# A change to a kernel

A Trainium2 kernel in raw Bass. Each change is traced through the code before it is run; then its result is given, and at the end why.

## The inputs

From the reference program:

~~~python
D_MODEL = 2048
BATCH = 1
SEQ = 256
DEPTH = 2
MIX_WIDTH = D_MODEL
A_HEAD_DIM = 64
A_WIDTH = 3 * D_MODEL // 8
A_Q_HEADS = A_WIDTH // A_HEAD_DIM
A_KV_HEADS = A_Q_HEADS // 3
A_GROUP = A_Q_HEADS // A_KV_HEADS
A_KV_WIDTH = A_KV_HEADS * A_HEAD_DIM
WINDOW = 128
ATTN_BLOCK = 128
ROPE_THETA = 500000.0
ROT_DIM = A_HEAD_DIM // 4
B_WIDTH = D_MODEL // 4
B_CONV_WIDTH = 31
C_HEAD_DIM = 128
C_HEADS = (MIX_WIDTH - A_WIDTH - B_WIDTH) // C_HEAD_DIM
C_WIDTH = C_HEADS * C_HEAD_DIM
C_CONV_WIDTH = 4
CHUNK = 64
EPS = 1e-6
MAX_POS_OFFSET = 4096
COL_SPLITS = (A_WIDTH, A_KV_WIDTH, A_KV_WIDTH, A_WIDTH,
              2 * B_WIDTH, B_WIDTH,
              3 * C_WIDTH, C_HEADS, C_HEADS, C_WIDTH)
IN_COLS = sum(COL_SPLITS)
HEAD_V = 128
N_HEADS_TOTAL = D_MODEL // HEAD_V
DIFF_HEADS = N_HEADS_TOTAL // 2
GLA_HEADS = N_HEADS_TOTAL // 4
RET_HEADS = N_HEADS_TOTAL - DIFF_HEADS - GLA_HEADS
DIFF_QK = HEAD_V // 2
GLA_DK = HEAD_V // 2
GLA_DV = HEAD_V
GLA_TAU = 16.0
def setup_inputs(seed=0):
    out = dict(first_inputs(seed))
    for name, value in second_inputs(seed + 1).items():
        if name != "x":
            out[name + "_2"] = value
    return out
def setup_inputs(seed=0):
    import zlib
    import numpy as np
    out = dict(_drawn_inputs(seed))
    spreads = {}
    factors = {'q_norm_w': 8.0,
     'k_norm_w': 8.0,
     'sinks': 18.779,
     'b_conv_b': 3.23,
     'b_ln_w': 6.011,
     'b_ln_b': 6.714,
     'b_pw_b': 3.665,
     'c_onorm_w': 3.172,
     'gla_gate_b_2': 4.125,
     'head_gain_2': 3.266,
     'ln2_g_2': 3.252,
     'conv_b_2': 3.287,
     'final_g_2': 8.457}
    for name, (base, spread) in spreads.items():
        noise = np.random.default_rng([zlib.crc32(name.encode()), seed]).standard_normal(out[name].shape)
        drawn = base * np.exp(spread * noise) if base else spread * noise
        out[name] = __import__('jax').numpy.asarray(drawn.astype(out[name].dtype))
    for name, factor in factors.items():
        out[name] = (out[name] * factor).astype(out[name].dtype)
    return out
~~~

## The kernel

This version passes the check below. Parts that the changes do not touch are left out, as marked.

~~~python
from contextlib import ExitStack
import math
import numpy as np
import concourse.bass as bass
from concourse import mybir
F32 = mybir.dt.float32
F32R = mybir.dt.float32r
I32 = mybir.dt.int32
ACT = mybir.ActivationFunctionType
ALU = mybir.AluOpType
AX = mybir.AxisListType
MUL, ADD, SUB, MAX, MIN, GE = ALU.mult, ALU.add, ALU.subtract, ALU.max, ALU.min, ALU.is_ge
D, T, IN1, IN2, DFF = 2048, 256, 6668, 6176, 5632
# ... lines 14 to 64 left out
    def at(self, name):
        return self.sem, self.place[name]
# ... lines 67 to 71 left out
    def at(self, n):
        return self.sem, n + 1
# ... lines 74 to 90 left out
    def product(ch, beg=0, end=None):
# ... lines 92 to 131 left out
        for name, _ in C1CH:
# ... lines 133 to 143 left out
        for name, _ in C2CH:
# ... lines 145 to 198 left out
    def add(phase, l, name, mat, segs, kts, row0=0, order=None):
# ... lines 200 to 226 left out
def program(nc, a, out):
    with ExitStack() as ctx:
        def sb(name, shape, dt=F32):
# ... lines 230 to 236 left out
        T, A, V, G, Y = nc.tensor, nc.scalar, nc.vector, nc.gpsimd, nc.sync
# ... lines 238 to 245 left out
        SM = sb("SM", [128, 768])
# ... lines 247 to 253 left out
        PS = ctx.enter_context(nc.psum_tensor("PS", [128, 8, 512], F32))
# ... lines 255 to 281 left out
        def bank(b, n=512):
            return PS[:, b, 0:n]
# ... lines 284 to 309 left out
        pw_in, lower_in, c2_in, gate_in, c3_in, bias_in = [sem(n + "_in") for n in ("pw", "lower", "c2", "gate", "c3", "bias")]
# ... lines 311 to 322 left out
        ea, ep, ed = [], [], []
        for name, _ in C1CH:
            if name in ("qa0", "qa1"):
                ea += [name + ".0", name + ".1"]
            elif name != "ba":
                ea += ([name + ".v0", name + ".v1"] if name == "va" else []) + [name + ".sc0", name + ".sc1"]
                ep += [name + ".tr"]
                n = 4 if name in conv4 else 2
                if name in conv4 + conv2:
                    ea += [f"{name}.k{c}" for c in range(n)] + [name + ".th"]
                    ed += [f"{name}.d{d}{c}" for d in (1, 2, 3) for c in range(n)] + [name + ".si"]
                    if n == 2:
                        ea += [name + ".zt"]
                        ed += [name + ".zg"]
                else:
                    ea += [name + (".cp" if name == "uba" else ".th")]
                    ed += [] if name == "uba" else [name + ".g"]
        e_act, e_pe, e_dve = steps("leave1_act", per_layer(ea)), steps("leave1_pe", per_layer(ep)), steps("leave1_dve", per_layer(ed))
# ... lines 341 to 368 left out
        i_pool = steps("base_pool", per_layer(["zero"] + [f"{n}{j}" for j in range(1, 31) for n in ("mul", "add")] + ["one"]))
        b_act = steps("b_act", per_layer(["id0", "id1", "id2", "id3", "sq", "vln", "vrs", "af0", "af1", "af2", "af3", "th",
                                          "pb0", "pb1", "pb2", "pb3"]))
        b_pe = steps("b_pe", per_layer(["mean", "var", "pw0", "pw1"]))
        b_dve = steps("b_dve", per_layer([f"t{j}_{c}" for j in range(30) for c in R4] + ["mu", "cen", "nrm", "si", "out"]))
        items = [(t, h0) for t in (1, 0) for h0 in range(0, 12, 2)]
        aa_, ap, ad = ["sq0", "sq1", "ln", "rs"], [f"qt{c}" for c in range(5)], ["ss0", "ss1", "qn0", "qn1"]
# ... lines 376 to 390 stand in the diff
        ad += ["gate0", "gate1"]
        a_act, a_pe, a_dve = steps("a_act", per_layer(aa_)), steps("a_pe", per_layer(ap)), steps("a_dve", per_layer(ad))
        fa, fp, fd = [], [], []
        for name, _ in C2CH:
            if name in ("gv", "rv", "dv0", "dv1"):
                fa += [name + ".0", name + ".1"]
            elif name != "ga":
                fa += [name + ".sc0", name + ".sc1"]
                fp += [name + ".tr"]
# ... lines 400 to 410 left out
        ga_ += ["gh0", "gs0", "gh1", "gs1", "gl0", "gr0", "gl1", "gr1"]
        gd += ["gn0", "gg00", "gg01", "gn1", "gg10", "gg11"]
        g_act, g_pe, g_dve = steps("gla_act", per_layer(ga_)), steps("gla_pe", per_layer(gp)), steps("gla_dve", per_layer(gd))
# ... lines 414 to 418 left out
        for t in range(PLACES):
            h, k = divmod(t, 4)
            dp += [f"tr{h - 2}"] if k == 0 and 2 <= h < 10 else []
            dp += [f"s{h}x", f"s{h}"] if k == 0 and h < 8 else []
            dp += [f"{n}{p}" for p in R4 for n, at in (("pv", PVAT[p]), ("om", OMAT[p])) if t == at]
            da += [f"ex{h}{k - 2}{i}" for i in R2] if h < 8 and k in (2, 3) else []
            da += [f"pt{h - 2}"] if k == 1 and 2 <= h < 10 else []
            da += [n + str(p) for p in R4 for two_, at in ((("oh", "os"), PVAT[p] + 1), (("ol", "or"), OMAT[p] + 1)) if t == at for n in two_]
            dd += [f"{n}" for p in R4 if t == ONAT[p] for n in (f"on{p}", f"og{p}0", f"og{p}1")]
            dd += [f"{n}{h}{k - 1}" for n in ("sb", "mx", "mn")] if h < 8 and k in (1, 2) else []
            dd += [f"{n}{h - 1}{q}" for q in R2 for n in ("rc", "rl", "pa", "pb")] if k == 0 and 1 <= h < 9 else []
        d_act, d_pe, d_dve = steps("diff_act", per_layer(da)), steps("diff_pe", per_layer(dp)), steps("diff_dve", per_layer(dd))
# ... lines 431 to 441 left out
        f_pe = steps("up_pe", [f"{l}.{c}.tr" for l in LL for c in ups])
# ... lines 443 to 502 left out
        XT, LX = ar(7680, 6, 128), ar(8448, 6, 128)
# ... lines 504 to 507 left out
        QK, QT, SQT = ar(12288, 2, 1024), ar(14336, 10, 256), ar(14336, 2, 1024)
        PW = ar(4608, 4, 512)
        RT = [ar(16384 + 128 * i, 128).rearrange("p (h d) -> p h d", d=8) for i in R4]
        SBUFS = [ar(12288 + 512 * i, 512) for i in R4]
# ... lines 512 to 525 left out
        AM = [SM[:, 240 + 8 * i:242 + 8 * i] for i in R4]
        AES = [SM[:, 242 + 8 * i:244 + 8 * i] for i in R4]
        ARS = [SM[:, 244 + 8 * i:246 + 8 * i] for i in R4]
# ... lines 529 to 534 left out
        SPZ = [ar(9216 + 1024 * k, 1024) for k in R4]
        AT, MB, BI = ar(9216, 4, 768), ar(13568, 896), ar(4096, 8, 384)
# ... lines 537 to 552 left out
        RS = [[SM[:, 164 + 16 * i + 8 * q:166 + 16 * i + 8 * q] for q in R2] for i in R2]
# ... lines 554 to 595 left out
        before = {1: chunks["1o", 0, 3], 2: chunks["1o", 1, 3], 3: chunks["2o", 0, 3], 4: chunks["up", 0, 21], 5: chunks["2o", 1, 3]}
        prm_parts, at = [[], []], 0
# ... lines 598 to 609 left out
        def pe_program():
            e = Engine()
            def tr(o, i, n=128):
                return T.transpose(o, i, ident[0:n, 0:n])
            def mm(o, lhs, rhs, start=True, stop=True):
                return T.matmul(o, lhs, rhs, start=start, stop=stop, skip_group_check=True)
# ... lines 616 to 752 left out
                def m(s):
                    return f"{l}.{s}"
# ... lines 755 to 788 left out
            def mixer_c(l):
                def m(s):
                    return f"{l}.{s}"
# ... lines 792 to 800 left out
                for g in R3:
                    if g == 2:
                        T.wait_ge(*c_dve.at(m("xg")))
                    for p in R4:
                        hh, t = pair_of(g, p)
# ... lines 806 to 823 left out
                for g in R3:
                    T.wait_ge(*c_act.at(m("nln2")))
                    for p in R4:
                        hh, t = pair_of(g, p)
# ... lines 828 to 830 left out
                for g in R3:
# ... lines 832 to 836 left out
                    for p in R4:
                        hh, t = pair_of(g, p)
# ... lines 839 to 842 left out
                    for p in R4:
                        hh, t = pair_of(g, p)
# ... lines 845 to 847 left out
                for g in R3:
                    T.wait_ge(*c_dve.at(m(("it1", "lt2", "it2")[g])))
                    for p in R2:
                        hh = 2 * g + p
# ... lines 852 to 895 left out
                for g in R3:
                    T.wait_ge(*c_dve.at(m("iv62")))
                    T.wait_ge(*e_dve.at(f"{l}.qkv4.si"))
                    for p in R4:
                        hh, t = pair_of(g, p)
# ... lines 901 to 915 left out
                for hh in range(6):
                    ins = mm(head(5 if hh < 4 else 6, hh % 4), TTM[:, 2 * hh + 1, :], RV[:, 2 * hh + 1, :])
# ... lines 918 to 921 left out
                for g in range(4):
                    if g > 0:
                        T.wait_ge(*c_act.at(m(f"hs{g - 1}")))
                        mm(bank(3 + g), ONES[:, :], OSQ[(g - 1) % 2]).then_inc(*c_pe(m(f"hm{g - 1}")))
                    if g < 3:
                        for p in R2:
                            hh = 2 * g + p
                            mm(head(4 + g, 2 * p), UU[:, 2 * hh, :], DT[:, 2 * hh, :])
                            mm(head(4 + g, 2 * p + 1), UU[:, 2 * hh, :], XT[:, hh, :], True, False)
                            ins = mm(head(4 + g, 2 * p + 1), UU[:, 2 * hh + 1, :], DT[:, 2 * hh + 1, :], False, True)
# ... lines 932 to 934 left out
            def mixer_a(l):
                def m(s):
                    return f"{l}.{s}"
                yield from e.until("qa0", "qa1")
                for _ in range(11):
                    yield
                for c2 in range(5):
                    T.wait_ge(*a_dve.at(m("rope_f1")))
                    if c2 > 0:
                        T.wait_ge(*a_act.at(m(f"qc{c2 - 1}")))
                    elif l > 0:
                        T.wait_ge(*b_act.at(f"{l - 1}.pb3"))
                    for e_ in R2:
                        c = 2 * c2 + e_
                        for t in R2:
                            o = slice(256 * e_ + 128 * t, 256 * e_ + 128 * t + 128)
                            if c < 8:
                                ins = tr(PS[:, 7, o], QK[:, t, 128 * c:128 * c + 128])
# ... lines 953 to 956 left out
                    ins.then_inc(*a_pe(m(f"qt{c2}")))
                    yield
                e.flags.add("qt")
                yield from e.until("c")
                T.wait_ge(*a_act.at(m("qc4")))
                T.wait_ge(*c_act.at(m("hl2")))
                for i in range(15):
                    if i == 3:
                        yield from e.until("va")
# ... lines 966 to 981 stand in the diff
                        t, h0 = items[i - 2]
                        W = 128 + 128 * t
                        T.wait_ge(*a_dve.at(m(f"nm{i - 2}")))
                        if i > 2:
                            T.wait_ge(*a_act.at(m(f"tc{i - 3}")))
                        for e_ in R2:
                            for k in range(1 + t):
                                o = W * e_ + 128 * k
                                ins = tr(PS[:, 6, o:o + 128], SBUFS[(i - 2) % 4][:, o:o + 128])
                        ins.then_inc(*a_pe(m(f"tr{i - 2}")))
                    if 0 <= i - 3 < 12:
                        t, h0 = items[i - 3]
                        W = 128 + 128 * t
                        T.wait_ge(*a_act.at(m(f"tc{i - 3}")))
                        T.wait_ge(*e_act.at(f"{l}.va.v1"))
                        if i > 3:
                            T.wait_ge(*a_dve.at(m(f"gt{i - 4}")))
                        for e_ in R2:
                            hh = h0 + e_
                            kv = hh // 3
                            base = 64 * (hh % 2)
                            for k in range(1 + t):
                                o = W * e_ + 128 * k
                                ins = mm(PS[base:base + 64, 7, 0:128], VV[:, k, 64 * kv:64 * kv + 64],
                                         SBUFS[(i - 3) % 4][:, o:o + 128], k == 0, k == t)
                        ins.then_inc(*a_pe(m(f"pv{i - 3}")))
# ... lines 1008 to 1013 left out
            def gla(l):
                def m(s):
                    return f"{l}.{s}"
                yield from e.until("ga")
                T.wait_ge(*n_act.at(f"2.{l}.out1"))
                for d in R2:
                    for t in R2:
                        o = 256 * d + 128 * t
                        ins = tr(PS[0:16, 4, o:o + 128], GA[:, t, 16 * d:16 * d + 16])
# ... lines 1023 to 1031 left out
                for _ in range(8):
# ... lines 1033 to 1061 left out
                for g in R2:
                    for e_ in R2:
                        hd = 2 * g + e_
                        for jt in R2:
                            ins = mm(PS[:, 4 + g, 256 * e_:256 * e_ + 256], GV[:, jt, 128 * hd:128 * hd + 128],
                                     AT[:, 2 * e_ + g, 256 * jt:256 * jt + 256], jt == 0, jt == 1)
                    ins.then_inc(*g_pe(m(f"go{g}")))
                yield
                yield from e.until("gr")
                for g in R2:
                    T.wait_ge(*g_act.at(m(f"gs{g}")))
                    mm(bank(4 + g), ONES[:, :], GSQ[g]).then_inc(*g_pe(m(f"gm{g}")))
                yield
                e.flags.add("gla")
            def diff(l):
# ... lines 1077 to 1083 stand in the diff
                    if t in PVAT:
                        yield from e.until(f"dv{PVAT.index(t) // 2}")
# ... lines 1086 to 1093 stand in the diff
                                ins = tr(PS[:, 4, o:o + 128], SC[h % 2][:, q, 128 * j:128 * j + 128])
                        ins.then_inc(*d_pe(m(f"tr{h - 2}")))
                    if k == 0 and h < 8:
                        T.wait_ge(*s_act.at(f"{l}.dk{h // 4}.cp"))
                        if h > 0:
                            T.wait_ge(*d_dve.at(m(f"sb{h - 1}1")))
                        for q in R2:
                            for i in R2:
# ... lines 1102 to 1105 left out
                    for p in R4:
                        if t == PVAT[p]:
                            T.wait_ge(*d_act.at(m(f"pt{2 * p + 1}")))
                            if p > 0:
                                T.wait_ge(*d_act.at(m(f"ol{p - 1}")))
# ... lines 1111 to 1116 left out
                            ins.then_inc(*d_pe(m(f"pv{p}")))
                        elif t == OMAT[p]:
                            T.wait_ge(*d_act.at(m(f"os{p}")))
                            mm(bank(5), ONES[:, :], PT[p % 2][:, 1, :]).then_inc(*d_pe(m(f"om{p}")))
# ... lines 1121 to 1123 left out
            def ret(l):
                def m(s):
                    return f"{l}.{s}"
                yield from e.until("gla")
                for _ in range(7):
# ... lines 1129 to 1133 left out
                for g in R2:
                    mm(bank(6 + g), RO, flat(RQK[:, 2 * g:2 * g + 2, :])).then_inc(*r_pe(m(f"rot{g}")))
                yield
                for g in R2:
                    T.wait_ge(*(r_dve.at(m("ro1")) if g == 0 else r_act.at(m("ol0"))))
                    for e_ in R2:
                        hd = 2 * g + e_
                        base, c = 64 * (hd % 2), hd // 2
                        for jt in R2:
                            ins = mm(PS[:, 6 + e_, 256 * jt:256 * jt + 256], RQK[base:base + 64, 2 + c, 128 * jt:128 * jt + 128],
                                     RQK[base:base + 64, c, :])
                        ins.then_inc(*r_pe(m(f"sc{g}{e_}")))
# ... lines 1146 to 1157 left out
                    mm(bank(7), ONES[:, :], RSQ).then_inc(*r_pe(m(f"om{g}")))
# ... lines 1159 to 1180 left out
        def act_program():
# ... lines 1182 to 1201 left out
            def prepare(r, c):
# ... lines 1203 to 1214 left out
                for t in R2:
                    if r + c + t > 0:
                        A.wait_ge(*p_sq.at(8 * r + 2 * c + t - 1))
                    act(JUNK, X[:, t, 512 * c:512 * c + 512], ACT.Square, accum_out=SS[:, t, c:c + 1]).then_inc(*p_sq())
# ... lines 1219 to 1222 left out
                if c == 3:
# ... lines 1224 to 1226 left out
                    act(RSTD, RSTD, ACT.Ln, bias=EPS, scale=1.0 / D).then_inc(*p_rs())
                    A.wait_ge(*p_rs.at(2 * r))
                    act(RSTD, RSTD, ACT.Exp, scale=-0.5).then_inc(*p_rs())
                if r == 6:
                    if c == 3:
                        for q in R4:
# ... lines 1233 to 1236 left out
                            act(XN[:, 0, o], XN[:, 0, o], ACT.Copy, scale=RSTD[:, 0:1]).then_inc(*n_act2())
# ... lines 1238 to 1240 left out
                for q in R2:
# ... lines 1242 to 1245 left out
                    act(Ah[:, k0:k0 + 2, :], GT[:, k0:k0 + 2, :], ACT.Copy).then_inc(*p_hi())
                e.flags.add(f"h{r}{c}")
            def set_up():
                for _ in range(11):
# ... lines 1250 to 1255 left out
                A.wait_ge(*u_dve.at("ab"))
# ... lines 1257 to 1261 left out
            def scaled(dst, ch, sems, names, o=0, n=512):
                A.wait_ge(*w_used.at(ch.end))
                A.wait_ge(*p_rs.at(2 * round_of(ch) + 1))
                for t in R2:
                    act(dst[:, t, 0:n], PS[:, 2 * (ch.index % 2) + t, o:o + n], ACT.Copy, scale=RSTD[:, t:t + 1]).then_inc(*sems(names[t]))
            def leave_narrow(ch, n, dst):
# ... lines 1268 to 1270 left out
                act(NARROW[0:n, 0:256], PS[0:n, 2 * s, 0:256], ACT.Copy).then_inc(*n_act(key + ".copy"))
                yield
                yield
                A.wait_ge(*n_pe.at(key))
                for t in R2:
                    act(dst[:, t, 0:n], PS[:, 2 * s + t, 256:256 + n], ACT.Copy, scale=RSTD[:, t:t + 1]).then_inc(*n_act(f"{key}.out{t}"))
                e.flags.add(ch.name)
# ... lines 1278 to 1284 stand in the diff
                    A.wait_ge(*p_lo.at(8 * l + 7))
                    act(flat(GT[:, 10:12, :]), prow(s)[:, 512:1024], ACT.Tanh, scale=0.5).then_inc(*e_act(k + ".zt"))
            def leave_first(ch):
                l, n, s = ch.l, ch.name, ch.index % 2
                k = f"{l}.{n}"
                if n == "ba":
                    return (yield from leave_narrow(ch, 12, BA))
                if n in ("qa0", "qa1"):
# ... lines 1293 to 1300 left out
                turned = [x for x, _ in C1CH if x not in ("ba", "qa0", "qa1")]
# ... lines 1302 to 1305 left out
                elif was == "ubg":
                    A.wait_ge(*e_dve.at(f"{l}.ubg.g"))
                elif was:
                    A.wait_ge(*e_pe.at(f"{l}.{was}.tr"))
# ... lines 1310 to 1314 left out
                A.wait_ge(*e_pe.at(k + ".tr"))
                if n in conv4 + conv2:
# ... lines 1317 to 1319 left out
                    for c in range(w):
                        act(Q[:, q0 + c, :], ptile(s, c), ACT.Copy, scale=P(("ccw", l), 54 + q0 + c)).then_inc(*e_act(f"{k}.k{c}"))
                    e.gens.append(tanh_conv(ch, q0, w))
                    yield
                elif n == "uba":
                    act(flat(HB), prow(s), ACT.Copy).then_inc(*e_act(k + ".cp"))
                elif n == "ubg":
# ... lines 1327 to 1332 left out
            def leave_second(ch):
# ... lines 1334 to 1344 left out
                if at:
                    A.wait_ge(*s_pe.at(f"{l}.{turned[at - 1]}.tr"))
# ... lines 1347 to 1349 left out
                A.wait_ge(*s_pe.at(k + ".tr"))
                if n == "gqk":
                    act(GQ, prow(s)[:, 0:512], ACT.Copy, scale=0.125).then_inc(*s_act(k + ".q"))
                    for d in R2:
                        act(QKE[d][:, 1, :], prow(s)[:, 512:1024], ACT.Copy).then_inc(*s_act(f"{k}.k{d}"))
# ... lines 1355 to 1379 left out
                def m(s):
                    return f"{l}.{s}"
# ... lines 1382 to 1419 left out
            def mixer_c(l):
                def m(s):
                    return f"{l}.{s}"
# ... lines 1423 to 1455 left out
                for r in range(6):
                    if r < 5:
                        squares(r + 1)
                    if r % 2:
                        p, b0 = r // 2, 5 if r == 3 else 4
                        A.wait_ge(*c_pe.at(m(f"nsum{r}")))
                        act(NS2[p], PS[:, b0:b0 + 2, :].rearrange("p b n -> p (b n)"), ACT.Ln, bias=EPS).then_inc(*c_act(m(f"nln{p}")))
                        A.wait_ge(*c_act.at(m(f"nln{p}")))
                        act(NS2[p], NS2[p], ACT.Exp, scale=-0.5).then_inc(*c_act(m(f"nrs{p}")))
# ... lines 1465 to 1468 left out
                for g in R3:
                    A.wait_ge(*c_pe.at(m(f"ta{g}")))
                    act(flat(TM[:, 4 * g:4 * g + 4, :]), bank(4 + g), ACT.Copy).then_inc(*c_act(m(f"tm{g}")))
                yield
                for g in R3:
                    A.wait_ge(*c_pe.at(m(f"ia5{g}")))
                    act(flat(AA[:, 4 * g:4 * g + 4, :]), bank(4 + g), ACT.Copy).then_inc(*c_act(m(f"aa5{g}")))
                yield
                yield
                for g in R3:
                    A.wait_ge(*c_pe.at(m(f"tb{g}")))
                    act(flat(TTM[:, 4 * g:4 * g + 4, :]), bank(4 + g), ACT.Copy).then_inc(*c_act(m(f"ttm{g}")))
                yield
                for g in R3:
                    A.wait_ge(*c_pe.at(m(f"ia6{g}")))
                    act(AA[64:128, 4 * g:4 * g + 4, 0:64], PS[64:128, 4 + g, 0:256].rearrange("p (a b) -> p a b", b=64),
                        ACT.Copy).then_inc(*c_act(m(f"aa6{g}")))
                yield
                yield
                yield from e.until("qkv3", "qkv4")
                yield
                yield
                for t, step in ((0, "u0"), (1, "u1")):
                    A.wait_ge(*c_pe.at(m(step)))
                    act(U4[:, 0:4, t, :], by128(bank(4 + t)), ACT.Copy).then_inc(*c_act(m(f"ua{t}")))
                    act(U4[:, 4:6, t, :], by128(bank(5 + t, 256)), ACT.Copy).then_inc(*c_act(m(f"ub{t}")))
# ... lines 1495 to 1498 left out
                for g in range(4):
                    if g > 0:
                        A.wait_ge(*c_pe.at(m(f"hm{g - 1}")))
                        act(OSQ[(g - 1) % 2], bank(3 + g), ACT.Ln, bias=EPS, scale=1.0 / 128).then_inc(*c_act(m(f"hl{g - 1}")))
                        A.wait_ge(*c_act.at(m(f"hl{g - 1}")))
                        act(OSQ[(g - 1) % 2], OSQ[(g - 1) % 2], ACT.Exp, scale=-0.5).then_inc(*c_act(m(f"hr{g - 1}")))
                    if g < 3:
# ... lines 1506 to 1508 left out
                        act(OB[g % 2], bank(4 + g), ACT.Copy).then_inc(*c_act(m(f"ho{g}")))
# ... lines 1510 to 1513 left out
            def mixer_a(l):
                def m(s):
                    return f"{l}.{s}"
                yield from e.until("qa0", "qa1")
                A.wait_ge(*e_act.at(m("qa1.1")))
                for t in R2:
                    act(SQT[:, t, :], QK[:, t, :], ACT.Square).then_inc(*a_act(m(f"sq{t}")))
                yield
                yield
                A.wait_ge(*a_dve.at(m("ss1")))
                act(KSS, KSS, ACT.Ln, bias=EPS, scale=1.0 / 64).then_inc(*a_act(m("ln")))
                A.wait_ge(*a_act.at(m("ln")))
                act(KSS, KSS, ACT.Exp, scale=-0.5).then_inc(*a_act(m("rs")))
                for _ in range(9):
                    yield
                for c2 in range(5):
                    A.wait_ge(*a_pe.at(m(f"qt{c2}")))
                    act(flat(QT[:, 2 * c2:2 * c2 + 2, :]), bank(7), ACT.Copy).then_inc(*a_act(m(f"qc{c2}")))
                    yield
                e.flags.add("qt")
                yield from e.until("c")
# ... lines 1535 to 1555 stand in the diff
                yield from e.until("va.z", "za0")
                yield
                e.flags.add("a")
            def gla(l):
                def m(s):
                    return f"{l}.{s}"
                A.wait_ge(*g_dve.at(m("l3")))
                act(LM, LM, ACT.Exp).then_inc(*g_act(m("le")))
# ... lines 1564 to 1567 left out
                z, x, u, _ = SPZ
                A.wait_ge(*g_pe.at(m("z1")))
                act(x, PS[:, 5:7, :].rearrange("p b n -> p (b n)"), ACT.Abs).then_inc(*g_act(m("za")))
                A.wait_ge(*g_act.at(m("za")))
                act(x, x, ACT.Exp, scale=-1.0).then_inc(*g_act(m("ze")))
# ... lines 1573 to 1575 left out
                act(x, u, ACT.Ln).then_inc(*g_act(m("zl")))
                yield
                A.wait_ge(*g_act.at(m("zl")))
                act(u, x, ACT.Exp, scale=-1.0).then_inc(*g_act(m("zi")))
                for _ in range(5):
                    yield
                A.wait_ge(*g_dve.at(m("sum6")))
                act(SUMS, SUMS, ACT.Exp).then_inc(*g_act(m("dec")))
# ... lines 1584 to 1590 left out
                for g in R2:
                    A.wait_ge(*g_pe.at(m(f"go{g}")))
                    act(GO[g], bank(4 + g), ACT.Copy).then_inc(*g_act(m(f"gh{g}")))
                    A.wait_ge(*g_act.at(m(f"gh{g}")))
                    act(GSQ[g], GO[g], ACT.Square).then_inc(*g_act(m(f"gs{g}")))
                yield
                yield from e.until("gr")
                for g in R2:
                    A.wait_ge(*g_pe.at(m(f"gm{g}")))
                    act(GSQ[g], bank(4 + g), ACT.Ln, bias=EPS, scale=1.0 / 128).then_inc(*g_act(m(f"gl{g}")))
                    A.wait_ge(*g_act.at(m(f"gl{g}")))
                    act(GSQ[g], GSQ[g], ACT.Exp, scale=-0.5).then_inc(*g_act(m(f"gr{g}")))
                yield
                e.flags.add("gla")
            def diff(l):
                def m(s):
                    return f"{l}.{s}"
                yield from e.until("gla", "dq0", "dk0")
                for t in range(PLACES):
# ... lines 1610 to 1614 left out
                    if h < 8 and k in (2, 3):
                        q = k - 2
                        s3 = two(SC[h % 2][:, q, :])
                        A.wait_ge(*d_dve.at(m(f"mn{h}{q}")))
                        for i in R2:
                            act(s3[:, i, :], s3[:, i, :], ACT.Exp, bias=MX[h % 2][q][:, i:i + 1],
                                accum_out=RS[h % 2][q][:, i:i + 1]).then_inc(*d_act(m(f"ex{h}{q}{i}")))
                    if k == 1 and 2 <= h < 10:
                        A.wait_ge(*d_pe.at(m(f"tr{h - 2}")))
                        if h >= 6 and h % 2 == 0:
                            A.wait_ge(*d_dve.at(m(f"og{h // 2 - 3}1")))
                        act(PT[(h - 2) // 2 % 2][:, h % 2, :], bank(4), ACT.Copy).then_inc(*d_act(m(f"pt{h - 2}")))
                    for p in R4:
                        o, sq = PT[p % 2][:, 0, :], PT[p % 2][:, 1, :]
                        if t == PVAT[p] + 1:
                            A.wait_ge(*d_pe.at(m(f"pv{p}")))
# ... lines 1631 to 1642 left out
                def m(s):
                    return f"{l}.{s}"
# ... lines 1645 to 1686 left out
            def leave_up(ch):
# ... lines 1688 to 1700 left out
                for i, q in enumerate(cols):
                    act(CV[u][:, i, :], PS[:, 4 + 2 * u + i // 2, 256 * (i % 2):256 * (i % 2) + 256], ACT.Identity,
                        bias=P(("fcb", l), q), scale=P(("fcw", l), 88 + q)).then_inc(*f_act(f"{k}.ct{i}"))
# ... lines 1704 to 1719 left out
        def dve_program():
# ... lines 1721 to 1786 left out
            def set_up():
# ... lines 1788 to 1800 left out
                PF, ang, kq, ab = SM[:, 0:2], SM[:, 8:24], SM[:, 24:40], SM[:, 40:56]
# ... lines 1802 to 1824 left out
                ts(ab, ab, -1.0, float(np.float32(math.pi / 2)), MUL, ADD).then_inc(*u_dve("ab"))
                yield
                for h in range(8):
                    V.wait_ge(*u_pe.at(f"row{h}"))
                    cp(BIASROW[h], bank(4 + h % 2)).then_inc(*u_dve(f"row{h}"))
# ... lines 1830 to 1840 left out
            def leave_first(ch):
# ... lines 1842 to 1847 left out
                    return
                if n == "va":
                    e.flags.add("va")
                yield
                yield
                if l == 0:
                    yield from e.until("prm")
# ... lines 1855 to 1860 stand in the diff
                            else:
                                V.wait_ge(*e_dve.at(f"{k}.d{d - 1}{c}"))
                            stt(Q[:, q0 + c, d:256], ptile(s, c)[:, 0:256 - d], P(("ccw", l), 18 * (3 - d) + q0 + c),
                                Q[:, q0 + c, d:256], MUL, ADD).then_inc(*e_dve(f"{k}.d{d}{c}"))
                    yield
                    q = flat(Q[:, q0:q0 + w, :])
                    V.wait_ge(*e_act.at(k + ".th"))
                    stt(q, TMF[:, 0:256 * w], 1.0, q, ADD, MUL).then_inc(*e_dve(k + ".si"))
                    if w == 2:
                        gate(ch, 10, 2, 512, e_act, e_dve, n + ".zt", n + ".zg")
                elif n == "ubg":
                    V.wait_ge(*e_act.at(k + ".th"))
                    stt(flat(HB), TMF, 1.0, flat(HB), ADD, MUL).then_inc(*e_dve(k + ".g"))
                elif n != "uba":
# ... lines 1875 to 1899 left out
            def mixer_b(l):
                def m(s):
                    return f"{l}.{s}"
                yield from e.until("set up", "ubg")
                yield
                for j in range(30):
                    d = 30 - j
                    for c in R4:
                        if j == 0:
                            V.wait_ge(*b_act.at(m(f"id{c}")))
                        else:
                            V.wait_ge(*b_dve.at(m(f"t{j - 1}_{c}")))
                        stt(ACC[:, c, d:256], HB[:, c, 0:256 - d], P(("bcw", l), 4 * j + c), ACC[:, c, d:256],
                            MUL, ADD).then_inc(*b_dve(m(f"t{j}_{c}")))
# ... lines 1914 to 1919 left out
                ts(TB[:, 0, :], bank(7, 256), 1.0 / 512, None, MUL).then_inc(*b_dve(m("mu")))
# ... lines 1921 to 1943 left out
            def mixer_c(l):
                def m(s):
                    return f"{l}.{s}"
# ... lines 1947 to 1981 left out
                for g in R3:
                    V.wait_ge(*c_pe.at(m(f"dm{g}")))
                    for p in R4:
                        hh, t = pair_of(g, p)
# ... lines 1986 to 2017 left out
                for g in R3:
                    pv, xt = by128(bank(4 + g)), XT[:, 2 * g:2 * g + 2, :]
# ... lines 2020 to 2039 left out
                for g in R3:
                    V.wait_ge(*c_pe.at(m(f"rvt{g}")))
                    for p in R4:
                        hh, t = pair_of(g, p)
                        ts(RV[:, 4 * g + p, :], head(4 + g, p), BETA[:, t, hh:hh + 1], None, MUL).then_inc(*c_dve(m(f"rv{g}{p}")))
# ... lines 2045 to 2049 left out
                tt(RV4[:, 0:4, 1, :], RV4[:, 0:4, 1, :], by128(bank(6)), SUB).then_inc(*c_dve(m("ra")))
                tt(RV4[:, 4:6, 1, :], RV4[:, 4:6, 1, :], by128(bank(4, 256)), SUB).then_inc(*c_dve(m("rb")))
# ... lines 2052 to 2066 left out
            def mixer_a(l):
                def m(s):
                    return f"{l}.{s}"
                yield from e.until("qa0", "qa1")
                for t in R2:
                    V.wait_ge(*a_act.at(m(f"sq{t}")))
                    red(KSS[:, 16 * t:16 * t + 16], SQT[:, t, :].rearrange("p (h d) -> p h d", d=64), AX.X, ADD).then_inc(*a_dve(m(f"ss{t}")))
                    yield
                yield
                V.wait_ge(*a_act.at(m("rs")))
                for t in R2:
                    qv = QK[:, t, :].rearrange("p (h d) -> p h d", d=64)
                    tt(qv, qv, KSS[:, 16 * t:16 * t + 16].unsqueeze(2).broadcast_to([128, 16, 64]), MUL).then_inc(*a_dve(m(f"qn{t}")))
                    yield
                for t in R2:
                    qh = QK[:, t, 0:768].rearrange("p (h d) -> p h d", d=64)
                    kh = QK[:, t, 768:1024].rearrange("p (h d) -> p h d", d=64)
                    V.wait_ge(*a_dve.at(m("qn1")))
                    tt(qh, qh, QW[l].unsqueeze(1).broadcast_to([128, 12, 64]), MUL).then_inc(*a_dve(m(f"qw{t}")))
                    tt(kh, kh, KW[l].unsqueeze(1).broadcast_to([128, 4, 64]), MUL).then_inc(*a_dve(m(f"kw{t}")))
                    yield
                V.wait_ge(*u_act.at("cos"))
                for t in R2:
# ... lines 2090 to 2093 left out
                    V.wait_ge(*a_dve.at(m("kw1" if t == 0 else "rope_f0")))
                    tt(RT[0], x1, cs, MUL).then_inc(*a_dve(m(f"rope_a{t}")))
                    tt(RT[1], x2, sn, MUL).then_inc(*a_dve(m(f"rope_b{t}")))
                    tt(RT[2], x2, cs, MUL).then_inc(*a_dve(m(f"rope_c{t}")))
                    tt(RT[3], x1, sn, MUL).then_inc(*a_dve(m(f"rope_d{t}")))
                    V.wait_ge(*a_dve.at(m(f"rope_d{t}")))
                    tt(x1, RT[0], RT[1], SUB).then_inc(*a_dve(m(f"rope_e{t}")))
                    tt(x2, RT[2], RT[3], ADD).then_inc(*a_dve(m(f"rope_f{t}")))
# ... lines 2102 to 2105 left out
                for _ in range(5):
                    yield
                e.flags.add("qt")
                yield from e.until("c")
                for i in range(15):
                    if i == 3:
                        yield from e.until("va")
                    if i < 12:
                        t, h0 = items[i]
# ... lines 2115 to 2121 stand in the diff
                        red(AM[b], s3, AX.X, MAX).then_inc(*a_dve(m(f"mx{i}")))
                        V.wait_ge(*a_dve.at(m(f"mx{i}")))
                        tt(AM[b], AM[b], SK[l][:, h0:h0 + 2], MAX).then_inc(*a_dve(m(f"mk{i}")))
                        V.wait_ge(*a_dve.at(m(f"mk{i}")))
                        ts(AM[b], AM[b], -1.0, None, MUL).then_inc(*a_dve(m(f"mn{i}")))
                    if 0 <= i - 1 < 12:
                        b, W = (i - 1) % 4, 128 + 128 * items[i - 1][0]
                        s3 = SBUFS[b][:, 0:2 * W].rearrange("p (a b) -> p a b", b=W)
                        V.wait_ge(*a_act.at(m(f"xb{i - 1}")))
                        tt(ARS[b], ARS[b], AES[b], ADD).then_inc(*a_dve(m(f"rs{i - 1}")))
                        V.wait_ge(*a_dve.at(m(f"rs{i - 1}")))
                        rcp(ARS[b], ARS[b]).then_inc(*a_dve(m(f"rc{i - 1}")))
                        V.wait_ge(*a_dve.at(m(f"rc{i - 1}")))
                        tt(s3, s3, ARS[b].unsqueeze(2).broadcast_to([128, 2, W]), MUL).then_inc(*a_dve(m(f"nm{i - 1}")))
                    if 0 <= i - 3 < 12:
                        t, h0 = items[i - 3]
                        V.wait_ge(*a_pe.at(m(f"pv{i - 3}")))
                        ts(OA[:, h0 // 2, 128 * t:128 * t + 128], bank(7, 128), 0.5, None, MUL).then_inc(*a_dve(m(f"gt{i - 3}")))
# ... lines 2140 to 2143 left out
                V.wait_ge(*a_dve.at(m("gt11")))
                for i, (j, name) in enumerate(((4, "va"), (0, "za0"))):
                    V.wait_ge(*e_dve.at(m(name + ".g")))
                    gt = GT[:, j:j + 4 - 2 * (j // 4), :]
                    tt(gt, gt, OA[:, j:j + 4 - 2 * (j // 4), :], MUL).then_inc(*a_dve(m(f"gate{i}")))
                yield
                e.flags.add("a")
            def gla(l):
                def m(s):
                    return f"{l}.{s}"
# ... lines 2154 to 2160 left out
                V.wait_ge(*g_act.at(m("le")))
# ... lines 2162 to 2175 left out
                V.wait_ge(*g_act.at(m("ze")))
# ... lines 2177 to 2183 left out
                V.wait_ge(*g_act.at(m("za")))
                ts(z, PS[:, 5:7, :].rearrange("p b n -> p (b n)"), -1.0, None, MUL).then_inc(*g_dve(m("zn")))
                yield
                V.wait_ge(*g_act.at(m("zi")))
# ... lines 2188 to 2219 left out
                for i in range(22):
# ... lines 2221 to 2226 left out
                    for d in R2:
                        if k != 1 + d and not (i == 21):
                            continue
                        pv = PS[:, 4 + 2 * d:6 + 2 * d, :].rearrange("p b (x n) -> p (b x) n", n=128)
# ... lines 2231 to 2257 left out
            def diff(l):
                def m(s):
                    return f"{l}.{s}"
# ... lines 2261 to 2263 left out
                for t in range(PLACES):
# ... lines 2265 to 2279 left out
                    if k in (1, 2) and h < 8:
                        q = k - 1
                        s3, mx = two(SC[h % 2][:, q, :]), MX[h % 2][q]
                        bias = BI[:, h, 128 - 128 * q:384 - 128 * q].unsqueeze(1).broadcast_to([128, 2, 256])
# ... lines 2284 to 2302 left out
                def m(s):
                    return f"{l}.{s}"
# ... lines 2305 to 2400 left out
        def pool_program():
# ... lines 2402 to 2415 left out
            def base(l):
                def m(s):
                    return f"{l}.{s}"
# ... lines 2419 to 2496 left out
        def _(eng):
            pe_program()
        @block.scalar
        def _(eng):
            act_program()
        @block.vector
        def _(eng):
            dve_program()
        @block.gpsimd
        def _(eng):
            pool_program()
        @block.sync
        def _(eng):
# ... lines 2510 to 2527 left out
~~~

## The check

Each version is built for the chip and then run in the instruction-level simulator with its race detector on. The run must end, and the outputs must be finite and agree with the reference within bounds. A version can fail by a data race, a semaphore race, a deadlock, NaN or inf, wrong values, a read of memory that it has not written, or a refusal by the build. The simulator fills memory that was never written with NaN and refuses most reads of bytes that still belong to an earlier tile.

## Change 1, to the kernel above

~~~diff
--- before.py
+++ after.py
@@ -376,15 +376,17 @@
         ad += [f"{n}{t}" for t in R2 for n in ("qw", "kw")] + [f"rope_{n}{t}" for t in R2 for n in "abcdef"]
         aa_ += [f"qc{c}" for c in range(5)]
         for i in range(len(items) + 3):
+            if 0 <= i - 3 < 12:
+                aa_ += [f"tc{i - 3}"]
+            if 0 <= i - 1 < 12:
+                aa_ += [f"{n}{i - 1}" for n in ("ea", "eb", "xa", "xb")]
             if i < 12:
                 ap += [f"s{i}x", f"s{i}"]
                 ad += [f"{n}{i}" for n in ("sb", "mx", "mk", "mn")]
-                aa_ += [f"{n}{i}" for n in ("ea", "eb", "xa", "xb")]
             if 0 <= i - 1 < 12:
                 ad += [f"{n}{i - 1}" for n in ("rs", "rc", "nm")]
             if 0 <= i - 2 < 12:
                 ap += [f"tr{i - 2}"]
-                aa_ += [f"tc{i - 2}"]
             if 0 <= i - 3 < 12:
                 ap += [f"pv{i - 3}"]
                 ad += [f"gt{i - 3}"]
@@ -966,16 +968,16 @@
                     if i < 12:
                         t, h0 = items[i]
                         W = 128 + 128 * t
-                        if i > 0:
-                            T.wait_ge(*a_dve.at(m(f"sb{i - 1}")))
-                        else:
+                        if i > 1:
+                            T.wait_ge(*a_dve.at(m(f"sb{i - 2}")))
+                        elif i == 0:
                             T.wait_ge(*b_act.at(m("vln")))
                         for e_ in R2:
                             hh = h0 + e_
                             kv = hh // 3
                             base = 64 * (hh % 2)
                             kt = (6 if kv % 2 == hh % 2 else 8) + kv // 2
-                            ins = mm(PS[:, 4 + e_, 0:W], QT[base:base + 64, hh // 2, 128 * t:128 * t + 128],
+                            ins = mm(PS[:, 4 + e_, 256 * (i % 2):256 * (i % 2) + W], QT[base:base + 64, hh // 2, 128 * t:128 * t + 128],
                                      QT[base:base + 64, kt, 0:W])
                             ins.then_inc(*a_pe(m(f"s{i}" + ("" if e_ else "x"))))
                     if 0 <= i - 2 < 12:
@@ -1077,7 +1079,6 @@
                 def m(s):
                     return f"{l}.{s}"
                 yield from e.until("gla", "dq0", "dk0")
-                T.wait_ge(*g_act.at(m("gl1")))
                 for t in range(PLACES):
                     if t == 16:
                         yield from e.until("dq1", "dk1")
@@ -1086,8 +1087,7 @@
                     h, k = divmod(t, 4)
                     if k == 0 and 2 <= h < 10:
                         T.wait_ge(*d_dve.at(m(f"pb{h - 2}1")))
-                        if h > 2:
-                            T.wait_ge(*d_act.at(m(f"pt{h - 3}")))
+                        T.wait_ge(*(d_act.at(m(f"pt{h - 3}")) if h > 2 else g_act.at(m("gl1"))))
                         for q in R2:
                             for j in R2:
                                 o = 256 * j + 128 * q
@@ -1278,7 +1278,8 @@
             def tanh_conv(ch, q0, w):
                 l, s = ch.l, ch.index % 2
                 k = f"{l}.{ch.name}"
-                yield
+                for _ in range(3 if ch.name == "qkv3" else 1):
+                    yield
                 A.wait_ge(*e_dve.at(f"{k}.d3{w - 1}"))
                 act(TMF[:, 0:256 * w], flat(Q[:, q0:q0 + w, :]), ACT.Tanh).then_inc(*e_act(k + ".th"))
                 if w == 2:
@@ -1535,21 +1536,21 @@
                 for i in range(15):
                     if i == 3:
                         yield from e.until("va")
-                    if i < 12:
-                        t, h0 = items[i]
-                        W, b = 128 + 128 * t, i % 4
+                    if 0 <= i - 3 < 12:
+                        W = 128 + 128 * items[i - 3][0]
+                        A.wait_ge(*a_pe.at(m(f"tr{i - 3}")))
+                        act(SBUFS[(i - 3) % 4][:, 0:2 * W], bank(6, 2 * W), ACT.Copy).then_inc(*a_act(m(f"tc{i - 3}")))
+                    if 0 <= i - 1 < 12:
+                        t, h0 = items[i - 1]
+                        W, b = 128 + 128 * t, (i - 1) % 4
                         s3 = SBUFS[b][:, 0:2 * W].rearrange("p (a b) -> p a b", b=W)
                         sk = SK[l][:, h0:h0 + 2]
-                        A.wait_ge(*a_dve.at(m(f"mn{i}")))
+                        A.wait_ge(*a_dve.at(m(f"mn{i - 1}")))
                         for e_ in R2:
                             act(s3[:, e_, :], s3[:, e_, :], ACT.Exp, bias=AM[b][:, e_:e_ + 1],
-                                accum_out=ARS[b][:, e_:e_ + 1]).then_inc(*a_act(m(f"e{'ab'[e_]}{i}")))
+                                accum_out=ARS[b][:, e_:e_ + 1]).then_inc(*a_act(m(f"e{'ab'[e_]}{i - 1}")))
                         for e_ in R2:
-                            act(AES[b][:, e_:e_ + 1], sk[:, e_:e_ + 1], ACT.Exp, bias=AM[b][:, e_:e_ + 1]).then_inc(*a_act(m(f"x{'ab'[e_]}{i}")))
-                    if 0 <= i - 2 < 12:
-                        W = 128 + 128 * items[i - 2][0]
-                        A.wait_ge(*a_pe.at(m(f"tr{i - 2}")))
-                        act(SBUFS[(i - 2) % 4][:, 0:2 * W], bank(6, 2 * W), ACT.Copy).then_inc(*a_act(m(f"tc{i - 2}")))
+                            act(AES[b][:, e_:e_ + 1], sk[:, e_:e_ + 1], ACT.Exp, bias=AM[b][:, e_:e_ + 1]).then_inc(*a_act(m(f"x{'ab'[e_]}{i - 1}")))
                     yield
                     if i == 11:
                         e.flags.add("scores")
@@ -1855,6 +1856,8 @@
                 if n in conv4 + conv2:
                     q0, w = 4 * int(n[3]), 4 if n in conv4 else 2
                     for d in (1, 2, 3):
+                        if d > 1 and n == "qkv3":
+                            yield
                         for c in range(w):
                             if d == 1:
                                 V.wait_ge(*e_act.at(f"{k}.k{c | 1}"))
@@ -2115,7 +2118,7 @@
                         W, b = 128 + 128 * t, i % 4
                         s3 = SBUFS[b][:, 0:2 * W].rearrange("p (a b) -> p a b", b=W)
                         mask = (MATT if t else MCAU).unsqueeze(1).broadcast_to([128, 2, W])
-                        pv = PS[:, 4:6, 0:W]
+                        pv = PS[:, 4:6, 256 * (i % 2):256 * (i % 2) + W]
                         V.wait_ge(*a_pe.at(m(f"s{i}")))
                         stt(s3, pv, 0.125, mask, MUL, ADD).then_inc(*a_dve(m(f"sb{i}")))
                         V.wait_ge(*a_dve.at(m(f"sb{i}")))
~~~

### Trace

1. The diff, hunk by hunk.
 - Step lists: `aa_` becomes `tc{i-3}`, then `ea..xb{i-1}` per trip. `ap` and `ad` are unchanged.
 - PE `mixer_a`: scores go to `PS[:, 4 + e_, 256*(i%2):256*(i%2)+W]`. The wait becomes `sb{i-2}` for i>1, none for i=1, and `vln` for i=0.
 - PE `diff`: the opening `gl1` wait moves to the h=2 transpose into bank 4.
 - ACT `tanh_conv`: three yields for `qkv3`.
 - ACT `mixer_a`: the copy from bank 6 comes first with index i-3, then the exponentials with index i-1.
 - DVE `leave_first`: a yield before d=2 and d=3 for `qkv3`.
 - DVE `mixer_a`: reads `PS[:, 4:6, 256*(i%2):256*(i%2)+W]`.

2. Does the ACT list match the issue order? Trip 0 issues nothing. Trip 1 issues ea0, eb0, xa0, xb0, and trip 2 issues those of 1. Trip 3 issues tc0, then ea2..xb2. Trip 12 issues tc9, then ea11..xb11; trip 13 issues tc10 and trip 14 tc11. The list loop runs 15 trips with the same two conditions in the same order. Names and increments agree.

3. Does the shifted pipeline close a wait cycle? PE trip i waits for `nm{i-2}` (DVE trip i-1), `tc{i-3}` (ACT trip i) and `gt{i-4}` (DVE trip i-1). ACT trip i waits for `tr{i-3}` (PE trip i-1) and `mn{i-1}` (DVE trip i-1). DVE trip i waits for `s{i}` (PE trip i, issued before that trip's other waits), `xb{i-1}` (ACT trip i) and `pv{i-3}` (PE trip i). Every edge points to an earlier trip, or within a trip along ACT → PE → DVE. No cycle forms in the printed lines.

4. Are the four SBUF slots still safe? `sb4` writes SBUFS[0], last used by item 0. DVE trip 3 waited for `pv0`, the last reader of that slot, and trip 4 follows it in program order. For i=11 the slot is 3, last used by item 7; trip 10 waited for `pv7`. AM[b] and ARS[b] are covered too, since DVE waited for `xb{i-4}` and performed `rs`, `rc` and `nm` for that item. This closes.

5. Column bounds: items 0 to 5 have t=1 and W=256, so odd trips use columns 256:512. Items 6 to 11 have W=128, so odd trips use 256:384. All lie inside 512 fp32, and DVE uses the same offsets. Each score matmul has start and stop both true, so the clearing of the bank's written-bits by the next start loses no open partial sum. Row bases are also stable: `hh` even gives base 0 and bank 4, `hh` odd gives base 64 and bank 5. The warning about two row tiles in one bank does not apply.

6. What orders the score matmul of trip i against the read `stt(s3, pv, 0.125, mask, MUL, ADD)` of trip i-1? By hand:
 - Trip 0: PE writes bank 4 columns 0:256 and increments `s0x`, then writes bank 5 and increments `s0`.
 - DVE waits for `s0` and reads banks 4 and 5, columns 0:256, incrementing `sb0` on completion.
 - Trip 1: `if i > 1` is false and `elif i == 0` is false, so PE waits for nothing. `mm(PS[:, 4, 256:512], ...)` follows at once. No tr or pv block exists on trips 0 and 1.
 Thus `s1x` writes bank 4 on all four quadrants while `sb0` may be reading bank 4 on all four quadrants.

7. The byte ranges are disjoint; does that save it? The Trainium skill's PSUM page says that a TensorE write and a VectorE read in one bank and quadrant collide even at disjoint columns, and that hardware reports an error rather than arbitrating. Its rule is to guard by bank and quadrant, not by address. Splitting the bank in halves therefore gives no protection; the old `sb{i-1}` wait did.

8. Does another printed wait restore the order on later trips? Between `s4` and `s5` PE issues tr2 after `nm2` and pv1 after `tc1` and `gt0`. `nm2` is DVE trip 3, after `sb3` but before `sb4`. `gt0` is also trip 3. `tc1` on ACT waits for `tr1` and comes after ACT's wait for `mn2`, which is DVE trip 2. So `sb4` is not covered when `s5` is issued, which waits for `sb3`. Trip 11 waits for `sb9`; its preceding tr8 needs `nm8` (DVE trip 9) and leaves `sb10` uncovered. The pair is open from trip 1 to trip 11. Other generators may put instructions between trips on PE, but a delay by issue position is not an order.

9. Does the surrounding kernel keep such bank pairs apart? `zn` in `gla` waits for `za`: both only read banks 5 and 6, ACT writing `x` and DVE writing `z`, so there is no data dependency between these two. In the convolution, DVE's d=1 step waits for `k{c | 1}`, the second 256-column tile of the same bank, although it only needs tile c. Both orders keep two engines off one bank (in `gla` DVE's earlier wait for `ze` already gives it), so the bank rule is live for this code.

10. The `diff` wait: `gl0` and `gl1` read banks 4 and 5. The first transpose into bank 4 is `tr0` at h=2, and it now waits for `gl1`. The first pv waits for `pt1`, which follows tr1 and hence `gl1`; om0 waits for `os0`, later still. The score banks at h=0 and 1 are in lines left out. PE itself waited for `gs0` and `gs1` in `gla`, which covers the older ACT copies. No fault is shown here.

11. The `qkv3` yields: DVE still waits for `d{d-1}{c}` before each later tap, and ACT still waits for `d33` before `th`. Whether `th` could be issued after the next chunk's `sc0`, upsetting the list order, depends on the scheduler lines left out.

12. The "scores" flag on ACT is still raised at i=11, while ea11..xb11 are now issued at trip 12. Its reader is left out, so nothing rests on it.

13. Ranking: the unordered pair `sb0` (DVE read of banks 4 and 5) against `s1x`/`s1` (PE write of the same banks) exists on every build, since no semaphore path joins them, and it recurs at every trip. The unseen lines for the yields and the flag are only possible faults. The forecast is a race report for a PSUM bank conflict in `mixer_a` of the first layer.

Verdict before the run: it fails with a data race (chance of passing: 9 in 100).

### Result

The version failed with a data race.

~~~text
PsumBankConflict: PSUM bank conflict (core 0): DVE READ(PS) and the earlier PE WRITE(PS) both use PSUM bank 4, partitions 0-31, and nothing orders them: the earlier instruction is PE instruction #1515 and engine DVE is only synchronized with PE instructions through #1502.
Prior Instruction I-1781 :  PE Matmult out=[dt.float32@PS_set+2304:[[4096, 128], [1, 256]]] in=[dt.float32@AR_set+15872:[[16896, 64], [1, 256]], dt.float32@AR_set+14720:[[16896, 64], [1, 128]]] start_tensor_calc=True stop_tensor_calc=True tile_size=(64, 128) tile_position=(0, 0)  update:S[a_pe]++1
Current Instruction I-23283 : DVE TensorScalarPtr wait:S[a_pe]>=7 out=[dt.float32@AR_set+12288:[[16896, 128], [1, 512]]] in=[dt.float32@PS_set+2048:[[4096, 128], [512, 2], [1, 256]], 0.125, dt.float32@C1_set+1280:[[1544, 128], [0, 2], [1, 256]]] op0=AluOpType.mult reverse0=False op1=AluOpType.add reverse1=False apply_transpose=False is_tensor_scalar_addr=False is_scalar_tensor_tensor=True is_tensor_tensor_scan=False negate_second_output=False  update:S[a_dve]++1
~~~

## Trying a fix

Steps 6 to 8 found this fault: PE instruction #1515, writing `PS_set+2304`, is `s1x` in bank 4; the DVE read waiting for `a_pe>=7` is `sb0`. Before writing either bank, PE needs `sb{i - 1}`, because column halves share a bank and quadrants.

~~~diff
--- before.py
+++ after.py
@@ -969,7 +969,7 @@
                         t, h0 = items[i]
                         W = 128 + 128 * t
-                        if i > 1:
-                            T.wait_ge(*a_dve.at(m(f"sb{i - 2}")))
-                        elif i == 0:
+                        if i > 0:
+                            T.wait_ge(*a_dve.at(m(f"sb{i - 1}")))
+                        else:
                             T.wait_ge(*b_act.at(m("vln")))
                         for e_ in R2:
~~~

The write of every trip now follows the last DVE read of banks 4 and 5. The new edge points from PE trip i to DVE trip i-1, so it closes no cycle with the shifted ACT steps, and no step list changes. The halves, the shifted ACT steps and the extra yields stay. The remaining risk is a fault hidden behind the first one, in the moved `gl1` wait, the `qkv3` yields or the early "scores" flag, whose neighbours are left out. Chance of passing: 83 in 100.

The patched version passed the check.

The run confirms that restoring the wait for `sb{i - 1}` removes the reported conflict and that no other fault stops the check; the patched version was not run on a chip. The patch cures the fault. It gives up the overlap of a trip's score matmuls with the previous trip's DVE read, so the column halves it keeps no longer serve a purpose. The moved `gl1` wait and the `qkv3` yields passed only together with the rest.

## Why change 1 failed

The rule that decides the case is that two engines may not touch one PSUM bank and quadrant unordered, even at disjoint columns. It comes from the Trainium skill's PSUM page. Before the change, the PE wait for `sb{i - 1}` kept each pair of score matmuls behind the DVE read of the trip before.

On a chip. The fault would do harm there too: per the same page, overlapping accesses raise `PSUM_COLLISION` and the reader mostly gets wrong data.

The trace in hindsight. Steps 6 and 7 decided it, and the message names the forecast pair. One detail of step 6 is false: `s1x` does not follow at once. DVE is synchronized through PE #1502, which is `s0`, while `s1x` is #1515, so other PE instructions stand between them; as step 8 says, such a delay is not an order.

Step 9 rested partly on the unseen definition of `ptile` for "of the same bank"; the verdict did not need it. Steps 10, 11 and 12 left doubts about the moved `gl1` wait, the `qkv3` yields and the "scores" flag. The patched version keeps all three and the shifted ACT order, so under this check none of them fails. The later trips of step 8 were not run to a report.

To carry over. When a PSUM buffer is doubled by splitting a bank into column halves and the wait on the reader is relaxed, check the pair by bank and quadrant rather than by columns, starting at the first trip that has no wait.
